# A change to a kernel

A Trainium2 kernel in raw Bass. Each change is traced through the code before it is run; then its result is given, and at the end why.

## The inputs

From the reference program:

~~~python
D_MODEL = 2048
BATCH = 1
SEQ = 256
DEPTH = 1
ATT_HEAD_DIM = 128
ATT_HEADS_PER_GROUP = 8
DILATION_GROUPS = ((128, 1), (512, 4), (2048, 16))
N_ATT_GROUPS = len(DILATION_GROUPS)
ATT_GROUP_WIDTH = ATT_HEADS_PER_GROUP * ATT_HEAD_DIM
ROPE_DIM = ATT_HEAD_DIM // 4
ROPE_THETA = 500000.0
ATT_BLOCK = 128
RET_HEADS = 8
RET_QK_DIM = D_MODEL // 16
RET_V_DIM = 2 * RET_QK_DIM
RET_CHUNK = 128
RET_ROT_BASE = 10000.0
N_EXPERT_GROUPS = 4
EXPERTS_PER_GROUP = 8
N_EXPERTS = N_EXPERT_GROUPS * EXPERTS_PER_GROUP
TOP_K = 2
EXPERT_HIDDEN = D_MODEL // 4
MOE_BLOCK = 128
ALPHA = (2.0 * DEPTH) ** 0.25
BETA = (8.0 * DEPTH) ** -0.25
LN_EPS = 1e-5
NEG_INF = -1e30
IN_SPLITS = (N_ATT_GROUPS * ATT_GROUP_WIDTH,) * 3 + (RET_HEADS * RET_QK_DIM,) * 2 + (RET_HEADS * RET_V_DIM,) * 2 + (D_MODEL,) * 2
IN_WIDTH = sum(IN_SPLITS)
kernel_name = "hybrid_dilated_attn_retention_hmoe_deepnorm"
_drawn_inputs = setup_inputs
def setup_inputs(seed: int = 0) -> dict:
    key = jax.random.key(seed)
    ks = jax.random.split(key, 17)
    f32 = jnp.float32
    L, D = DEPTH, D_MODEL
    nrm = lambda k, shape, scale: jax.random.normal(k, shape, f32) * scale
    return {
        "x": nrm(ks[0], (BATCH, SEQ, D), 1.0),
        "positions": jnp.broadcast_to(jnp.arange(SEQ, dtype=jnp.int32), (BATCH, SEQ)),
        "w_in": nrm(ks[1], (L, D, IN_WIDTH), D ** -0.5),
        "w_branch_attn": nrm(ks[2], (L, ATT_GROUP_WIDTH, D), ATT_GROUP_WIDTH ** -0.5),
        "w_branch_ret": nrm(ks[3], (L, RET_HEADS * RET_V_DIM, D), (RET_HEADS * RET_V_DIM) ** -0.5),
        "w_out": nrm(ks[4], (L, D, D), BETA * D ** -0.5),
        "ln1_scale": 1.0 + nrm(ks[5], (L, D), 0.02),
        "ln1_bias": nrm(ks[6], (L, D), 0.02),
        "w_group_router": nrm(ks[7], (L, D, N_EXPERT_GROUPS), D ** -0.5),
        "b_group_router": nrm(ks[8], (L, N_EXPERT_GROUPS), 0.01),
        "w_expert_router": nrm(ks[9], (L, N_EXPERT_GROUPS, D, EXPERTS_PER_GROUP), D ** -0.5),
        "b_expert_router": nrm(ks[10], (L, N_EXPERT_GROUPS, EXPERTS_PER_GROUP), 0.01),
        "w_expert_gate": nrm(ks[11], (L, N_EXPERTS, D, EXPERT_HIDDEN), D ** -0.5),
        "w_expert_up": nrm(ks[12], (L, N_EXPERTS, D, EXPERT_HIDDEN), D ** -0.5),
        "w_expert_down": nrm(ks[13], (L, N_EXPERTS, EXPERT_HIDDEN, D), BETA * EXPERT_HIDDEN ** -0.5),
        "ln2_scale": 1.0 + nrm(ks[14], (L, D), 0.02),
        "ln2_bias": nrm(ks[15], (L, D), 0.02),
    }
def setup_inputs(seed=0):
    import zlib
    import numpy as np
    out = dict(_drawn_inputs(seed))
    spreads = {}
    factors = {'b_group_router': 18.636, 'b_expert_router': 8.0, 'ln2_scale': 7.768, 'ln2_bias': 7.664}
    for name, (base, spread) in spreads.items():
        noise = np.random.default_rng([zlib.crc32(name.encode()), seed]).standard_normal(out[name].shape)
        drawn = base * np.exp(spread * noise) if base else spread * noise
        out[name] = __import__('jax').numpy.asarray(drawn.astype(out[name].dtype))
    for name, factor in factors.items():
        out[name] = (out[name] * factor).astype(out[name].dtype)
    return out
~~~

## The kernel

This version passes the check below. Parts that the changes do not touch are left out, as marked.

~~~python
import math
from contextlib import ExitStack
import numpy as np
import concourse.bass as bass
from concourse import mybir
F32 = mybir.dt.float32
F32R = mybir.dt.float32r
I32 = mybir.dt.int32
ALU = mybir.AluOpType
ACT = mybir.ActivationFunctionType
AX_X = mybir.AxisListType.X
P = 128
SEQ = 256
TOK = SEQ // P
D = 2048
KD = D // P
CH = 512
# ... lines 18 to 27 left out
NE, NGRP, EPG = 32, 4, 8
HID = 512
KH = HID // P
ROWS = 64
ASSIGN = SEQ * 2
MORE = ASSIGN // ROWS
ALPHA = 2.0 ** 0.25
# ... lines 35 to 90 left out
UNITS = 6
GU = 4
KB2 = KH // (UNITS - GU)
# ... lines 94 to 97 left out
PAIRS = 4
def place(kind, e):
    return 3 * e + (-1, 0, 4)[kind]
ORDER = sorted((place(kind, e), kind, e) for e in range(2 * PAIRS) for kind in range(3))
def loads_until(kind, k, parts):
    at = place(kind, k)
    return sum(1 for p, kd, _ in ORDER if p <= at and p % PAIRS == at % PAIRS and kd in parts)
LAST_PAIR = place(2, NE - 3) % PAIRS
MORE_PAIRS = (1, 2, 3)
ALL_LOADS = [[sum(1 for e in range(NE) for kind in range(3)
                  if (LAST_PAIR if (kind, e) == (2, NE - 1) else place(kind, e) % PAIRS) == q
                  and (c == 0 or kind < 2 or e >= NE - 2)) for c in range(2)] for q in range(PAIRS)]
EARLY = {14: (1, 0, 0), 30: (0, 0, 0)}
ROUTER_AT = (3, 4, 5, 6, 7, 8, 9)
WR_LOADS = 1 + NGRP + 2 * 2 + 2
Z_TURN = {10: 0, 18: 1, 26: 2}
Z_COPY = {n + 2: j for n, j in Z_TURN.items()}
Z_LOGIT = {n + 4: j for n, j in Z_TURN.items()}
CC_AT = 16
FILL = 7
# ... lines 118 to 127 left out
C_MASK = C_KS + 2 * TOK * HH
C_END = C_MASK + KEYS
# ... lines 130 to 137 left out
def constants():
    t = np.arange(P)
    first = np.zeros((P, C_END), np.float32)
    col = C_MASK
    for tile in range(TOK):
        q = tile * P + t[:, None]
        k = np.arange((tile + 1) * P)[None, :]
        for window, dilation in GROUPS:
            ok = (k <= q) & (q - k <= window) & ((q - k) % dilation == 0)
            first[:, col:col + k.size] = np.where(ok, 0.0, NEG)
            col += k.size
    first[:, C_ID:C_ID + P] = np.eye(P)
    first[:, C_TRI:C_TRI + P] = t[:, None] <= t[None, :]
    inv_a = 500000.0 ** (-np.arange(0, 2 * ROT_A, 2) / (2 * ROT_A))
    inv_r = 10000.0 ** (-np.linspace(0.0, 1.0, ROT_R))
    first[:, C_INV:C_INV + NI] = np.concatenate([inv_a, inv_r])
    gamma = 1.0 - 2.0 ** (-5.0 - np.arange(HEADS))
    n = (np.arange(TOK)[None, :] * P + t[:, None]).astype(np.float64)
    for half in range(2):
        for tile in range(TOK):
            for h in range(HH):
                at = (half * TOK + tile) * HH + h
                g = gamma[half * HH + h]
                first[:, C_QS + at] = g ** n[:, tile]
                first[:, C_KS + at] = g ** -n[:, tile] * DH ** -0.5
# ... lines 163 to 168 left out
    route[:, R_ROW] = t % ROWS
    route[:, R_ID:R_ID + P] = np.eye(P)
    return first, route
def build(nc, x, positions, w_in, w_branch_attn, w_branch_ret, w_out, ln1_scale, ln1_bias,
# ... lines 173 to 176 left out
    def at(name, kb, shape, dtype=F32):
        return nc.alloc_sbuf_tensor_at(name, [P, *shape], dtype, offset=base + int(kb * KB) // 32 * 32)
# ... lines 179 to 203 left out
    ON = at("ON", 203.2, [TOK, DH])
# ... lines 205 to 210 left out
    SUM = at("SUM", 206.8, [TOK])
    RS = at("RS", 206.85, [TOK])
    EPS = at("EPS", 207.75, [TOK])
    BST = at("BST", 206.9, [TOK, 6])
    MV = at("MV", 206.95, [TOK, 2])
# ... lines 216 to 232 left out
    Z = at("Z", 180, [TOK, D])
    XC = at("XC", 176, [TOK, CH])
    W = [at(f"W{q}", kb, [2, 8 * CH]) for q, kb in enumerate((112, 48, 144, 80))]
# ... lines 236 to 245 left out
    LSB = at("LSB", 202.05, [2, KD])
# ... lines 247 to 249 left out
    XG = at("XG", 44, [2 * CH])
# ... lines 251 to 254 left out
    NHF = at("NHF", 202.75, [TOK])
# ... lines 256 to 279 left out
    LATER = at("LATER", 41, [2, TOK, NE])
    AC = small("AC", [TOK, NE])
    CUM = small("CUM", [TOK, NE])
# ... lines 283 to 295 left out
    ITAB = small("ITAB", [MORE + 1], I32)
    XE = at("XE", 16, [2, KD, ROWS])
# ... lines 298 to 300 left out
    HT = at("HT", 30, [KH, ROWS])
    YH = at("YH", 32, [2 * CH], F32R)
    YL = at("YL", 36, [2 * CH], F32R)
    S1B = at("S1B", 24, [D])
    B1B = at("B1B", 32, [D])
    S2B = at("S2B", 112, [D])
    B2B = at("B2B", 120, [D])
    DIAG = at("DIAG", 40, [2, 2 * TOK, P])
    HIT = at("HIT", 40, [2, SEQ])
    HITW = at("HITW", 42, [2, SEQ])
    GS = at("GS", 31, [SEQ], F32R)
    YPR = at("YPR", 176, [2 * SEQ])
    WTR = at("WTR", 178, [2 * SEQ])
    BS2 = at("BS2", 199.75, [4, 6])
    MV2 = at("MV2", 200, [TOK, 2])
    VE2 = at("VE2", 200.1, [TOK])
    RSTD2 = at("RSTD2", 200.2, [TOK])
    PBASE = at("PBASE", 200.3, [1])
    WROW = at("WROW", 200.4, [1])
    WROWL = at("WROWL", 200.44, [1])
    GSL = at("GSL", 44, [SEQ], F32R)
# ... lines 322 to 329 stand in the diff
    PST, PNS = 0, NE
    def sem(name):
        return ctx.enter_context(nc.semaphore(name))
    raw_landed = [sem(f"raw_landed{i}") for i in range(RING)]
    hi_done, lo_done, tile_used = sem("hi_done"), sem("lo_done"), sem("tile_used")
    sums_read = sem("sums_read")
    x_landed = [sem(f"x_landed{q}") for q in range(4)]
    warm_ready = sem("warm_ready")
    pos_landed, c_landed, m_landed = sem("pos_landed"), sem("c_landed"), sem("m_landed")
    x_turned, x_high, x_low, red_done, trig_done = (sem("x_turned"), sem("x_high"), sem("x_low"),
                                                    sem("red_done"), sem("trig_done"))
    nat_ready, rotated, g_used = sem("nat_ready"), sem("rotated"), sem("g_used")
    turned, turn_read = sem("turned"), sem("turn_read")
    scored, masked, exped = sem("scored"), sem("masked"), sem("exped")
    p_turned, pt_act, pt_dve, o_done, o_norm = (sem("p_turned"), sem("pt_act"), sem("pt_dve"),
                                                sem("o_done"), sem("o_norm"))
    r_scored, r_masked, r_done, r_stats, r_rstd, r_norm, r_turned, r_read = (
        sem("r_scored"), sem("r_masked"), sem("r_done"), sem("r_stats"), sem("r_rstd"),
        sem("r_norm"), sem("r_turned"), sem("r_read"))
    b_high, b_low, m_ready, m_turned, m_read = (sem("b_high"), sem("b_low"), sem("m_ready"),
                                                sem("m_turned"), sem("m_read"))
    y_read, xc_landed, z_done = sem("y_read"), sem("xc_landed"), sem("z_done")
    m_high, m_low = sem("m_high"), sem("m_low")
    rc_landed, wr_landed, ln_stats, ln_rstd, nmr_ready = (
        sem("rc_landed"), sem("wr_landed"), sem("ln_stats"), sem("ln_rstd"), sem("nmr_ready"))
    router_ready, cc_sums, cc_read, z3_done, zt_turned, zt_read, lg_sums = (
        sem("router_ready"), sem("cc_sums"), sem("cc_read"), sem("z3_done"), sem("zt_turned"), sem("zt_read"),
        sem("lg_sums"))
    z_norm = sem("z_norm")
    placed, diag_ready, row_sums, row_read = sem("placed"), sem("diag_ready"), sem("row_sums"), sem("row_read")
    g_max, g_exp, v_diff, v_exp, assigned, counted, val_ready, row_done, table_ready = (
        sem("g_max"), sem("g_exp"), sem("v_diff"), sem("v_exp"), sem("assigned"), sem("counted"),
        sem("val_ready"), sem("row_done"), sem("table_ready"))
    sel_ready, gathered, xg_stored, xe_turned, xe_stored = (sem("sel_ready"), sem("gathered"), sem("xg_stored"),
                                                            sem("xe_turned"), sem("xe_stored"))
    members, ranked, xe_half, xe_first = sem("members"), sem("ranked"), sem("xe_half"), sem("xe_first")
    w_landed = [[sem(f"w_landed{q}_{c}") for c in range(2)] for q in range(PAIRS)]
    gu_used, d_used, w_ready = sem("gu_used"), sem("d_used"), sem("w_ready")
# ... lines 368 to 377 stand in the diff
    w_a_k = w_branch_attn.rearrange("l (k p) n -> p (l k) n", p=P)
    w_r_k = w_branch_ret.rearrange("l (k p) n -> p (l k) n", p=P)
    w_o_k = w_out.rearrange("l (k p) n -> p (l k) n", p=P)
    gate_w = w_expert_gate.rearrange("l e (j p k) h -> p (l e) j (k h)", p=P, k=KQ)
    up_w = w_expert_up.rearrange("l e (j p k) h -> p (l e) j (k h)", p=P, k=KQ)
    whole_down = w_expert_down.rearrange("l e (p k) d -> p (l e) (k d)", p=P)
    down_w = w_expert_down.rearrange("l e (p u b) d -> p (l e) u (b d)", u=UNITS - GU, b=KB2)
# ... lines 385 to 389 left out
    def split_high(act, tile, i, turn):
        act.wait_ge(raw_landed[i % RING], (turn + i // RING) * 16 + 16)
        act.wait_ge(tile_used, tile + 1)
        act.activation(WH[:, i % RING], RAW[:, i % RING], ACT.Copy).then_inc(hi_done, 1)
    def split_low(dve, tile, i):
        dve.wait_ge(hi_done, tile + 1)
        dve.tensor_tensor(WL[:, i % RING], RAW[:, i % RING], WH[:, i % RING].bitcast(F32),
                          ALU.subtract).then_inc(lo_done, 1)
    def multiply_tile(pe, tile, i, high, low, k0, bank, first, last):
        pe.wait_ge(lo_done, tile + RING + 1)
        for j in range(KT):
            for t in range(TOK):
                hs, ls = (s[:, k0 + j, t * P:(t + 1) * P] for s in (high, low))
                wh, wl = WH[:, i % RING, j], WL[:, i % RING, j]
                end = last and j == KT - 1
                pe.matmul(PS[:, bank + t], hs, wh, start=first and j == 0, stop=False)
# ... lines 406 to 409 left out
    def y_bank(last):
        return 0 if last else 2
# ... lines 412 to 415 left out
    def _(sp):
# ... lines 417 to 420 left out
        for half in range(2):
            for c, (_, _, col, step) in enumerate(CHUNKS):
                for i in range(TPC):
                    load_tile(sp, half * TILES + c * TPC + i, i,
                              w_in_k[:, KT * i:KT * i + KT, half * step + col:half * step + col + CH])
# ... lines 426 to 433 left out
        def load_block(kind, k, expert, c):
            q = place(kind, k) % PAIRS
            sp.dma_start(W[q][:, c], (gate_w, up_w)[c][:, bass.ds(expert, 1), kind, :]
                         .rearrange("p e n -> p (e n)")).then_inc(w_landed[q][c], 16)
        def load_first(item, k):
            sp.wait_ge(d_used, item * 2 - 2)
            for c in range(2):
                load_block(0, k, item, c)
        def load_second(item, k):
            sp.wait_ge(gu_used, item * GU + 2)
            for c in range(2):
                load_block(1, k, item, c)
        def load_down(item, k):
            q = place(2, k) % PAIRS
# ... lines 448 to 456 stand in the diff
                sp.dma_start(WSG[:].rearrange("p j (b g) -> p j b g", b=4),
                             w_group_router.rearrange("l (j p b) g -> p (l j) b g", p=P, b=4),
                             allow_slow_non_contiguous=True).then_inc(wr_landed, 16)
            elif m <= NGRP:
# ... lines 461 to 505 left out
        sp.dma_start(S1B[:], ln1_scale.broadcast_to((P, D))).then_inc(s1_landed, 16)
        sp.dma_start(B1B[:], ln1_bias.broadcast_to((P, D))).then_inc(s1_landed, 16)
# ... lines 508 to 516 left out
        with sp.Fori(1, NE // PAIRS - 1) as i:
            for k in range(PAIRS):
                load_first(i * PAIRS + k, k)
                load_second(i * PAIRS + k, k)
                load_down(i * PAIRS + (k - 1), (k - 1) % PAIRS)
        for e in range(NE - PAIRS, NE):
            load_first(e, e % PAIRS)
            load_second(e, e % PAIRS)
# ... lines 525 to 533 stand in the diff
        sp.wait_ge(table_ready, 1)
        n_more = sp.value_load(ITAB[0:1, MORE:MORE + 1], min_val=0, max_val=MORE)
        with sp.If(n_more > 0):
            with sp.Fori(0, MORE) as i:
                with sp.If(i < n_more):
                    sp.wait_ge(d_used, i * 2 + (NE + 1) * 2)
                    expert = sp.value_load(ITAB[0:1, bass.ds(i, 1)], min_val=0, max_val=NE - 1)
                    for kind in range(2):
                        for c in range(2):
                            sp.dma_start(W[MORE_PAIRS[kind]][:, c], (gate_w, up_w)[c][:, bass.ds(expert, 1), kind, :]
                                         .rearrange("p e n -> p (e n)")).then_inc(w_landed[MORE_PAIRS[kind]][c], 16)
                    sp.dma_start(W[MORE_PAIRS[2]][:].rearrange("p u n -> p (u n)"), whole_down[:, bass.ds(expert, 1), :]
                                 .rearrange("p e d -> p (e d)")).then_inc(w_landed[MORE_PAIRS[2]][0], 16)
        for n, (t, c0, width) in enumerate(PIECES):
            sp.wait_ge(rows_done, n + 1)
            sp.dma_start(out_rows[:, t, c0:c0 + width], Z[:, t, c0:c0 + width]).then_inc(stored, 16)
        sp.wait_ge(stored, 16 * len(PIECES))
    @block.tensor
    def _(pe):
        ident = CST[:, C_ID:C_ID + P]
        pe.sem_inc(gu_used, GU)
        pe.sem_inc(d_used, UNITS - GU)
# ... lines 556 to 590 left out
        def att_turn(half, h):
            pe.wait_ge(exped, half * HH + h + 1)
            for n in range(9):
                bank, col = (S0, n) if n < 3 else (S1 + (n - 3) // 4, (n - 3) % 4)
                mm = pe.transpose(PS[:, bank, col * P:(col + 1) * P], SM[:, n * P:(n + 1) * P], ident)
# ... lines 596 to 769 left out
        def gather(item):
# ... lines 771 to 773 left out
            for n in range(2):
                for t in range(TOK):
                    for m in range(2):
                        c0 = (2 * m + n) * CH
                        mm = pe.matmul(PS[m * ROWS:(m + 1) * ROWS, 2 + n], SEL[:, t], ZN[:, t, c0:c0 + CH],
# ... lines 779 to 788 left out
        def gate_up(item, k4, q, rows, more=False):
# ... lines 790 to 792 left out
            pair_q = MORE_PAIRS[q] if more else place(q, k4) % PAIRS
            for m in range(2):
                if more:
                    pe.wait_ge(w_landed[pair_q][m], item * 16 + 16 * (ALL_LOADS[pair_q][m] + 1 - NE))
                elif m == 0:
                    pe.wait_ge(w_landed[pair_q][0], item * 12 + (16 * loads_until(q, k4, (0, 1, 2)) - 12 * k4))
                else:
                    pe.wait_ge(w_landed[pair_q][1], item * 8 + (16 * loads_until(q, k4, (0, 1)) - 8 * k4))
            for j in range(KQ):
# ... lines 802 to 804 left out
                elif by_place:
                    pe.wait_ge(xe_stored, 1)
                for m in range(2):
                    mm = pe.matmul(PS[m * ROWS:(m + 1) * ROWS, 0], rows[:, k, 0:ROWS],
                                   W[pair_q][:, m, j * HID:(j + 1) * HID], start=k == 0, stop=k == KD - 1)
            mm.then_inc(gu_used, 2)
        def turn_hidden(item):
            for b in range(KH):
                mm = pe.transpose(PS[:, 1, b * ROWS:(b + 1) * ROWS],
                                  HB[0:ROWS].rearrange("p (c b) -> p b c", b=KH)[:, b],
                                  RC[0:ROWS, R_ID:R_ID + ROWS])
            mm.then_inc(h_turned, 1)
        def turn_hidden_more(item):
            pe.wait_ge(h_ready, item + 1)
            for b in range(KH):
                mm = pe.matmul(PS[:, 1, b * ROWS:(b + 1) * ROWS],
# ... lines 821 to 834 stand in the diff
                    pe.wait_ge(w_landed[pair_q][0], item * 16 + 16 * (ALL_LOADS[pair_q][0] + 1 - NE))
                elif b == 0:
                    pe.wait_ge(w_landed[pair_q][0], item * 12 + (16 * loads_until(2, k4, (0, 1, 2)) - 12 * k4))
# ... lines 838 to 848 stand in the diff
            for n in range(2):
                pe.wait_ge(added, item * 4 + (2 * t + n + 1))
                for part, y, ready in ((0, YH, y_act), (1, YL, y_dve)):
                    if t == 0:
                        pe.wait_ge(ready, item * 2 + (n + 1))
                    for m in range(2):
                        mm = pe.matmul(PS[:, 4 + 2 * n + m], GS[m * ROWS:(m + 1) * ROWS, t * P:(t + 1) * P],
                                       y[m * ROWS:(m + 1) * ROWS, n * CH:(n + 1) * CH],
                                       start=part == 0, stop=part == 1)
                mm.then_inc(spread, 1)
        def spread_last(item, t, n):
            last = item == NE - 1
            gs, parts = (GSL, (YHL, YLL)) if last else (GS, (YH, YL))
            for part in range(2):
                for m in range(2):
                    mm = pe.matmul(PS[:, last_bank(t, n) + m], gs[m * ROWS:(m + 1) * ROWS, t * P:(t + 1) * P],
                                   parts[part][m * ROWS:(m + 1) * ROWS, n * CH:(n + 1) * CH],
                                   start=part == 0 and not last, stop=part == 1 and last)
            mm.then_inc(spread, 1)
# ... lines 868 to 891 left out
        down(0, 0, range(KH), first=True)
        def ahead(i, k):
            k1, k2 = (k + 1) % PAIRS, (k + 2) % PAIRS
# ... lines 895 to 897 left out
            spread_rows(i, 0)
            gather(i + 3)
            gate_up(i + 2, k2, 1, take(k % 2))
            pe.wait_ge(added, i * 4 + 3)
            turn_rows(i + 3)
            down(i + 1, k1, range(KH))
            pe.wait_ge(xe_stored, (i + 4) * QS)
            spread_rows(i, 1)
        with pe.Fori(0, NE // PAIRS - 1) as four:
            for k in range(PAIRS):
                ahead(four * PAIRS + k, k)
        ahead(NE - 4, 0)
        pe.wait_ge(h_ready, NE - 1)
# ... lines 911 to 923 stand in the diff
        for t, n in ((0, 0), (0, 1), (1, 0)):
            spread_last(NE - 2, t, n)
        pe.wait_ge(g_ready, NE)
        for n in range(2):
# ... lines 928 to 930 left out
        for item in (NE - 2, NE - 1):
            spread_last(item, 1, 1)
        n_more = pe.value_load(ITAB[0:1, MORE:MORE + 1], min_val=0, max_val=MORE)
        with pe.If(n_more > 0):
            with pe.Fori(0, MORE) as i:
                with pe.If(i < n_more):
                    pe.wait_ge(y_dve, (i + NE) * 2)
                    gather(i + NE)
                    pe.wait_ge(added, (i + NE) * 4 + 2)
                    turn_rows(i + NE)
                    for q in range(QS):
                        gate_up(i + NE, 0, q, take(0), more=True)
                    turn_hidden_more(i + NE)
                    down(i + NE, 0, range(KH), more=True)
                    for t in range(TOK):
                        spread_rows(i + NE, t)
    @block.scalar
    def _(act):
# ... lines 949 to 951 left out
        def high_x(b):
            act.wait_ge(x_turned, b + 1)
            act.activation(XH[:, 2 * b:2 * b + 2].rearrange("p k n -> p (k n)"), PS[:, 2 + b % X_BANKS],
                           ACT.Copy).then_inc(x_high, 1)
        def read_chunk(half, c):
# ... lines 957 to 959 left out
            if c in NATS:
# ... lines 961 to 963 left out
                elif before:
                    act.wait_ge(g_used, half * len(GRS) + GRS.index(before[-1]) + 1)
                if kind == "gr":
                    act.activation(TH[:], src, ACT.Tanh, scale=0.5)
                act.activation(NAT[:], src, ACT.Copy).then_inc(nat_ready, 1)
            elif kind == "va":
                act.activation(VA[:, g], src, ACT.Copy).then_inc(sums_read, 1)
            elif kind == "vr":
                act.activation(VR[:, g], src, ACT.Copy).then_inc(sums_read, 1)
            else:
                dst = GT[:, half:half + 1, g // 2, :, (g % 2) * CH:(g % 2 + 1) * CH]
                act.activation(dst.rearrange("p o t n -> p (o t) n"), src, ACT.Tanh,
                               scale=0.5).then_inc(sums_read, 1)
        def read_turn(half, n, kind, a, t):
# ... lines 978 to 986 left out
            act.activation(dst, src, ACT.Copy).then_inc(turn_read, 1)
        def att_exp(half, h):
            act.wait_ge(masked, half * HH + h + 1)
            act.activation(SM[:, 0:NG * P], SM[:, 0:NG * P], ACT.Exp, bias=NM[:, 0:1],
                           accum_out=SUM[:, 0:1])
            act.activation(SM[:, NG * P:KEYS], SM[:, NG * P:KEYS], ACT.Exp, bias=NM[:, 1:2],
                           accum_out=SUM[:, 1:2]).then_inc(exped, 1)
        def att_pt(half, h):
            act.wait_ge(p_turned, half * HH + h + 1)
            act.activation(PT[:, NG * P:KEYS], PS[:, S1:S2 + 1].rearrange("p b n -> p (b n)")[:, 0:NG * SEQ],
                           ACT.Copy).then_inc(pt_act, 1)
        def ret_read(half, h):
            act.wait_ge(r_turned, half * HH + h + 1)
            act.activation(RT[:, half * 2 * HH + 2 * h:half * 2 * HH + 2 * h + 2].rearrange("p f n -> p (f n)"), PS[:, S2],
                           ACT.Copy).then_inc(r_read, 1)
        def branch_high(q):
            for k in (2 * q, 2 * q + 1):
                high, src = (OH[:, k], OT[:, k]) if k < HEADS else (RH[:, k - HEADS], RT[:, k - HEADS])
                act.activation(high, src, ACT.Copy).then_inc(b_high, 1)
# ... lines 1006 to 1034 left out
        def read_merged(j, t):
            act.wait_ge(m_turned, TOK * j + t + 1)
            act.activation(MT[:, 4 * j:4 * j + 4, t * P:(t + 1) * P],
                           PS[:, S0 + t].rearrange("p (b n) -> p b n", b=4),
                           ACT.Copy, scale=0.5).then_inc(m_read, 1)
        def merged_high(q):
            for k in (2 * q, 2 * q + 1):
                act.activation(MH[:, k], MT[:, k], ACT.Copy).then_inc(m_high, 1)
# ... lines 1043 to 1056 left out
        for n in range(OUT):
# ... lines 1058 to 1064 left out
            if n in Z_COPY:
# ... lines 1066 to 1068 left out
                for t in range(TOK):
                    act.activation(ZTJ[t][:], PS[:, 6 + t], ACT.Copy).then_inc(zt_read, 1)
        for t in range(TOK):
            act.wait_ge(zt_turned, 3 * TOK + t + 1)
            act.activation(ZT3[:, t], PS[:, 6 + t], ACT.Copy).then_inc(zt_read, 1)
        act.wait_ge(nmr_ready, 1)
        for t in range(TOK):
            act.activation(ZN[:, t], Z[:, t], ACT.Identity, bias=NMR[:, t:t + 1],
                           scale=RSTD1[:, t:t + 1]).then_inc(z_norm, 1)
# ... lines 1078 to 1081 left out
        def hidden_tanh(item):
            act.wait_ge(gu_used, item * GU + 2 * GU)
            if isinstance(item, int):
                act.wait_ge(scaled, 1)
            act.activation(TG[0:ROWS], PS[0:ROWS, 0], ACT.Tanh, scale=0.5).then_inc(tanh_done, 1)
        def rows_copy(item):
            for n in range(2):
                act.wait_ge(gathered, item * 2 + (n + 1))
                last = act.activation(XG[:, n * CH:(n + 1) * CH], PS[:, 2 + n], ACT.Copy)
            last.then_inc(xg_stored, 1)
        def rows_scaled(item, buf):
            first = isinstance(item, int) and item == 0
            if first:
# ... lines 1095 to 1097 left out
            for j in range(QS):
                for k in range(KQ):
                    if first and j == 0 and k == 4:
                        act.wait_ge(xe_turned, 1)
                    if first and j == 0 and k:
                        last.then_inc(xe_first, 1)
                    c0, at_k = k % 4 * P + j * ROWS, KQ * j + k
                    last = act.activation(XE[:, buf, at_k], PS[:, 4 + k // 4, c0:c0 + ROWS], ACT.Identity,
                                          bias=LSB[:, 1, at_k:at_k + 1], scale=LSB[:, 0, at_k:at_k + 1])
                last.then_inc(xe_stored, 1)
        def hidden_copy(item, ht=HT):
            act.wait_ge(h_turned, item + 1)
# ... lines 1110 to 1120 stand in the diff
            hidden_copy(item)
            rows_copy(item + 2)
            hidden_tanh(item + 1)
            rows_scaled(item + 2, buf)
            y_high(item)
# ... lines 1126 to 1132 left out
            ahead(2 * i + 1, 1)
            ahead(2 * i + 2, 0)
        ahead(NE - 3, 1)
        hidden_copy(NE - 2)
        hidden_tanh(NE - 1)
# ... lines 1138 to 1155 stand in the diff
                with act.If(i < n_more):
                    rows_copy(i + NE)
                    rows_scaled(i + NE, 0)
                    hidden_tanh(i + NE)
# ... lines 1160 to 1166 stand in the diff
        def angles(part):
            if part == 0:
                dve.wait_ge(c_landed, 16)
                dve.wait_ge(pos_landed, 16)
                dve.tensor_copy(POSF[:], POSI[:])
# ... lines 1172 to 1181 left out
            if part == 1:
                whole = 1.5 * 2.0 ** 23
                dve.tensor_scalar(TURN[:], TURN[:], whole, whole, ALU.add, ALU.subtract)
# ... lines 1185 to 1189 left out
            if part == 2:
# ... lines 1191 to 1204 left out
        def low_x(b):
            dve.wait_ge(x_high, b + 1)
            dve.tensor_tensor(XL[:, 2 * b:2 * b + 2].rearrange("p k n -> p (k n)"), PS[:, 2 + b % X_BANKS],
                              XH[:, 2 * b:2 * b + 2].rearrange("p k n -> p (k n)").bitcast(F32),
                              ALU.subtract).then_inc(x_low, 1)
        def rotate(half, c):
# ... lines 1211 to 1222 left out
            last = dve.tensor_tensor(nat[:, :, :, 0:2 * n], nat[:, :, :, 0:2 * n], tmp[:, :, :, 0:2 * n],
                                     ALU.add)
            if kind in ("qa", "ka"):
                last.then_inc(rotated, 1)
# ... lines 1227 to 1255 left out
        def att_norm(half, h):
            dve.wait_ge(o_done, half * HH + h + 1)
            for t in range(TOK):
                last = dve.tensor_scalar(ON[:, t], PS[:, S0, t * P:(t + 1) * P], RS[:, t:t + 1], None, ALU.mult)
            last.then_inc(o_norm, 1)
# ... lines 1261 to 1266 left out
        def ret_norm(half, h):
# ... lines 1268 to 1271 left out
            for t in range(TOK):
                last = dve.bn_aggr(MV[:, t], BST[:, t])
            last.then_inc(r_stats, 1)
# ... lines 1275 to 1282 left out
        def branch_low(q):
            for k in (2 * q, 2 * q + 1):
# ... lines 1285 to 1287 left out
                dve.tensor_tensor(low, src, high.bitcast(F32), ALU.subtract).then_inc(b_low, 1)
# ... lines 1289 to 1373 left out
        def merged_low(q):
            for k in (2 * q, 2 * q + 1):
                dve.wait_ge(m_high, k + 1)
                dve.tensor_tensor(ML[:, k], MT[:, k], MH[:, k].bitcast(F32), ALU.subtract).then_inc(m_low, 1)
# ... lines 1378 to 1431 left out
        dve.tensor_tensor(G4[:], LOG[:, :, 0:NGRP], over(GMX, NGRP), ALU.subtract).then_inc(g_max, 1)
# ... lines 1433 to 1450 left out
        dve.tensor_tensor(V2[:], V2[:], V1[:], ALU.subtract).then_inc(v_diff, 1)
# ... lines 1452 to 1454 left out
        for t in range(TOK):
            last = dve.tensor_tensor(CUM[:, t], LATER[:, 0, 0], LATER[:, 0, 1], ALU.add)
        last.then_inc(assigned, 1)
# ... lines 1458 to 1462 left out
        dve.wait_ge(s1_landed, 32)
# ... lines 1464 to 1524 left out
        dve.scalar_tensor_tensor(BLK[:], BLK[:], float(ROWS), RANK[:], ALU.mult, ALU.add)
# ... lines 1526 to 1529 left out
        for t in range(TOK):
            last = dve.scalar_tensor_tensor(Z[:, t], B1B[:], ALPHA, Z[:, t], ALU.mult, ALU.add)
        last.then_inc(scaled, 1)
# ... lines 1533 to 1545 left out
        for f, v in enumerate((YPOS, WT)):
            for n in range(2):
                for t in range(TOK):
                    last = dve.tensor_scalar(DIAG[:, f, TOK * n + t], ident, v[:, n, t:t + 1], None, ALU.mult)
        last.then_inc(diag_ready, 1)
# ... lines 1551 to 1561 left out
        def hidden(item):
            dve.wait_ge(tanh_done, item + 1)
            dve.scalar_tensor_tensor(SG[0:ROWS], TG[0:ROWS], 1.0, PS[0:ROWS, 0], ALU.add, ALU.mult)
            dve.drain()
            dve.scalar_tensor_tensor(HB[0:ROWS], SG[0:ROWS], 0.5, PS[ROWS:2 * ROWS, 0], ALU.mult,
                                     ALU.mult).then_inc(h_ready, 1)
        def row_weights(item, wrow=WROW):
            dve.drain()
            dve.tensor_scalar(PBASE[:], PBASE[:], float(ROWS), None, ALU.add)
            dve.drain()
            dve.tensor_scalar(HIT[:].rearrange("p n t -> p (n t)"), YPR[:], PBASE[:, 0:1], None, ALU.is_equal)
            dve.drain()
            dve.tensor_tensor(HITW[:].rearrange("p n t -> p (n t)"), HIT[:].rearrange("p n t -> p (n t)"),
                              WTR[:], ALU.mult)
            dve.drain()
            dve.tensor_reduce(wrow[:], HITW[:].rearrange("p n t -> p (n t)"), AX_X, ALU.add).then_inc(w_ready, 1)
        def row_tokens(item, gs=GS):
            dve.drain()
            dve.tensor_tensor(gs[:], HIT[:, 0], HIT[:, 1], ALU.add).then_inc(g_ready, 1)
        def y_low(item, last=False):
            for n in range(2):
                dve.wait_ge(y_act, item * 2 + (n + 1))
                dve.scalar_tensor_tensor((YLL if last else YL)[:, n * CH:(n + 1) * CH], PS[:, y_bank(last) + n],
# ... lines 1585 to 1607 stand in the diff
            dve.wait_ge(row_sums, f + 1)
            dve.tensor_copy(rows[:], PS[:, 6 + f]).then_inc(row_read, 1)
        select_next(3)
        dve.wait_ge(row_done, 1)
        dve.tensor_copy(ITAB[0:1, 0:MORE + 1], PS[0:1, 6, 0:MORE + 1]).then_inc(table_ready, 1)
        dve.tensor_scalar(PBASE[:], RC[:, R_ROW:R_ROW + 1], float(-ROWS), None, ALU.add)
        hidden(1)
        row_weights(0)
        row_tokens(0)
        with dve.Fori(0, NE - 4) as i:
            y_low(i)
            add_rows(i, 0)
            select_next(i + 4)
            hidden(i + 2)
# ... lines 1622 to 1641 stand in the diff
                with dve.If(i < n_more):
                    select_next(i + NE)
                    hidden(i + NE)
                    row_weights(i + NE)
                    row_tokens(i + NE)
                    y_low(i + NE)
                    for t in range(TOK):
# ... lines 1649 to 1671 stand in the diff
        pool.memset(EPS[:], LN_EPS)
        pool.drain()
        def rstd(var, tmp, dst, half_neg, wait, value, done):
            pool.wait_ge(wait, value)
            pool.tensor_tensor(tmp, var, EPS[:, 0:tmp.shape[1]], ALU.add)
            pool.drain()
            pool.tensor_tensor(dst, tmp, half_neg, ALU.pow).then_inc(done, 1)
        for half in range(2):
            for h in range(HH):
                rstd(MV[:, :, 1], VE[:], RSTD[:], HALFN[:], r_stats, half * HH + h + 1, r_rstd)
        pool.wait_ge(ln_stats, 1)
        pool.tensor_tensor(RSTD1[:], VE1[:], NHF[:], ALU.pow).then_inc(ln_rstd, 1)
# ... lines 1684 to 1693 stand in the diff
        "w_expert_up", "w_expert_down", "ln2_scale", "ln2_bias"]
def kernel(**inputs):
    import numpy as _np
    import concourse.bacc as _bacc
# ... lines 1698 to 1701 left out
    first, route = constants()
    both = [(n, _np.ascontiguousarray(inputs[n])) for n in _INS] + [("first", first), ("route", route)]
# ... lines 1704 to 1706 left out
    args.append(nc.dram_tensor("out_dram", (1, SEQ, D), _mybir.dt.float32, kind="ExternalOutput").ap())
# ... lines 1708 to 1710 left out
~~~

## The check

Each version is built for the chip and then run in the instruction-level simulator with its race detector on. The run must end, and the outputs must be finite and agree with the reference within bounds. A version can fail by a data race, a semaphore race, a deadlock, NaN or inf, wrong values, a read of memory that it has not written, or a refusal by the build. The simulator fills memory that was never written with NaN and refuses most reads of bytes that still belong to an earlier tile.

## Change 1, to the kernel above

~~~diff
--- before.py
+++ after.py
@@ -322,8 +322,9 @@
     HTL = at("HTL", 45, [KH, ROWS])
     YHL = at("YHL", 16, [2 * CH], F32R)
     YLL = at("YLL", 20, [2 * CH], F32R)
-    JUNK = at("JUNK", 16, [D])
-    SUMS = at("SUMS", 201.6, [3])
+    JUNK = at("JUNK", 128, [D])
+    ZC = [at("ZC0", 136, [D]), at("ZC1", 16, [D])]
+    SUMS = at("SUMS", 201.6, [TOK, 4])
     PS = ctx.enter_context(nc.psum_tensor("PS", [P, 8, CH], F32))
     S0, S1, S2, TB = 4, 5, 6, 7
     PL = 2 * P
@@ -368,10 +369,12 @@
     tanh_done, h_ready, h_turned, ht_ready = sem("tanh_done"), sem("h_ready"), sem("h_turned"), sem("ht_ready")
     y_act, y_dve, g_ready, spread, added = (sem("y_act"), sem("y_dve"), sem("g_ready"),
                                             sem("spread"), sem("added"))
-    s1_landed, s2_landed, scaled, c_stats, c_rstd, rows_done, stored = (
-        sem("s1_landed"), sem("s2_landed"), sem("scaled"), sem("c_stats"), sem("c_rstd"),
+    s1_landed, s2_landed, scaled, c_rstd, rows_done, stored = (
+        sem("s1_landed"), sem("s2_landed"), sem("scaled"), sem("c_rstd"),
         sem("rows_done"), sem("stored"))
-    a_steps, a_stats, z_more = sem("a_steps"), sem("a_stats"), sem("z_more")
+    a_steps, a_mean, a_stats, z_more, first_half, last_landed = (
+        sem("a_steps"), sem("a_mean"), sem("a_stats"), sem("z_more"), sem("first_half"),
+        sem("last_landed"))
     x_rows = x.rearrange("b (t p) d -> p (b t) d", p=P)
     out_rows = out.rearrange("b (t p) d -> p (b t) d", p=P)
     w_in_k = w_in.rearrange("l (k p) n -> p (l k) n", p=P)
@@ -448,9 +451,6 @@
             sp.wait_ge(gu_used, item * GU + 2 * GU)
             sp.dma_start(W[q][:].rearrange("p u n -> p (u n)"), whole_down[:, bass.ds(item, 1), :]
                          .rearrange("p e d -> p (e d)")).then_inc(w_landed[q][0], 16)
-        def load_down_halves(expert, q):
-            for u in range(2):
-                sp.dma_start(W[q][:, u], down_w[:, expert, u, :]).then_inc(w_landed[q][u], 16)
         def load_router(m):
             if m == 0:
                 sp.wait_ge(tile_used, T2 + RING)
@@ -525,9 +525,14 @@
             if e < NE - 1:
                 load_down(e - 1, (e - 1) % PAIRS)
         sp.wait_ge(gu_used, NE * GU)
-        load_down_halves(NE - 2, place(2, NE - 2) % PAIRS)
+        for u in range(2):
+            q = place(2, NE - 2) % PAIRS
+            sp.dma_start(W[q][:, u], down_w[:, NE - 2, u, :]).then_inc(w_landed[q][u], 16)
         sp.wait_ge(d_used, (NE - 1) * 2)
-        load_down_halves(NE - 1, LAST_PAIR)
+        sp.dma_start(W[LAST_PAIR][:, 0], down_w[:, NE - 1, 0, :]).then_inc(w_landed[LAST_PAIR][0], 16)
+        for b in range(KB2):
+            sp.dma_start(W[LAST_PAIR][:, 1, b * D:(b + 1) * D],
+                         down_w[:, NE - 1, 1, b * D:(b + 1) * D]).then_inc((w_landed[LAST_PAIR][1], last_landed)[b], 16)
         sp.wait_ge(gu_used, NE * GU + 2)
         sp.dma_start(S2B[:], ln2_scale.broadcast_to((P, D))).then_inc(s2_landed, 16)
         sp.dma_start(B2B[:], ln2_bias.broadcast_to((P, D))).then_inc(s2_landed, 16)
@@ -821,14 +826,14 @@
                                HB[0:ROWS].rearrange("p (c b) -> p b c", b=KH)[:, b],
                                RC[0:ROWS, R_ID:R_ID + ROWS], start=True, stop=True)
             mm.then_inc(h_turned, 1)
-        def down(item, k4, blocks, first=False, halves=False, last=False, more=False):
-            pair_q = MORE_PAIRS[2] if more else LAST_PAIR if last else place(2, k4) % PAIRS
+        def down(item, k4, blocks, first=False, halves=False, more=False):
+            pair_q = MORE_PAIRS[2] if more else place(2, k4) % PAIRS
             for b in blocks:
                 if b == 0:
                     pe.wait_ge(ht_ready, item + 1)
-                    if not first and not last:
+                    if not first:
                         pe.wait_ge(y_dve, item * 2)
-                if halves or last:
+                if halves:
                     if b % KB2 == 0:
                         pe.wait_ge(w_landed[pair_q][b // KB2], 16 * ALL_LOADS[pair_q][b // KB2])
                 elif b == 0 and more:
@@ -838,11 +843,37 @@
                 for n in range(2):
                     for m in range(2):
                         col = (b % KB2) * D + (2 * m + n) * CH
-                        mm = pe.matmul(PS[m * ROWS:(m + 1) * ROWS, y_bank(last) + n], (HTL if last else HT)[:, b],
+                        mm = pe.matmul(PS[m * ROWS:(m + 1) * ROWS, y_bank(False) + n], HT[:, b],
                                        W[pair_q][:, b // KB2, col:col + CH], start=b == 0,
                                        stop=b == KH - 1)
                 if b % KB2 == KB2 - 1:
                     mm.then_inc(d_used, 1)
+        def down_last():
+            item = NE - 1
+            pe.wait_ge(ht_ready, item + 1)
+            for b in range(KH):
+                u = b // KB2
+                if b == 0:
+                    pe.wait_ge(w_landed[LAST_PAIR][0], 16 * ALL_LOADS[LAST_PAIR][0])
+                elif b == KB2:
+                    pe.wait_ge(w_landed[LAST_PAIR][1], 16 * ALL_LOADS[LAST_PAIR][1])
+                elif b == KH - 1:
+                    pe.wait_ge(last_landed, 16)
+                for n in range(2):
+                    for m in range(2):
+                        col = (b % KB2) * D + (2 * m + n) * CH
+                        mm = pe.matmul(PS[m * ROWS:(m + 1) * ROWS, y_bank(True) + n], HTL[:, b],
+                                       W[LAST_PAIR][:, u, col:col + CH], start=b == 0, stop=b == KH - 1)
+                    if b == KH - 1 and n == 0:
+                        mm.then_inc(first_half, 1)
+                if b % KB2 == KB2 - 1:
+                    mm.then_inc(d_used, 1)
+        def spread_third_last(n, at):
+            for part, y in ((0, YH), (1, YL)):
+                for m in range(2):
+                    mm = pe.matmul(PS[:, at + m], GS[m * ROWS:(m + 1) * ROWS, P:2 * P],
+                                   y[m * ROWS:(m + 1) * ROWS, n * CH:(n + 1) * CH], start=part == 0, stop=part == 1)
+            mm.then_inc(spread, 1)
         def spread_rows(item, t):
             if t == 0:
                 pe.wait_ge(g_ready, item + 1)
@@ -911,13 +942,16 @@
         gate_up(NE - 1, 3, 0, take(1))
         turn_hidden(NE - 2)
         spread_rows(NE - 3, 0)
+        spread_third_last(0, 2)
         gate_up(NE - 1, 3, 1, take(1))
-        spread_rows(NE - 3, 1)
+        pe.wait_ge(added, (NE - 3) * 4 + 4)
+        spread_third_last(1, 6)
+        pe.wait_ge(added, (NE - 3) * 4 + 5)
         down(NE - 2, 2, (0, 1), halves=True)
         pe.wait_ge(h_ready, NE)
         turn_hidden(NE - 1)
         down(NE - 2, 2, (2, 3), halves=True)
-        down(NE - 1, 3, range(KH), last=True)
+        down_last()
         pe.wait_ge(g_ready, NE - 1)
         pe.wait_ge(y_dve, (NE - 1) * 2)
         pe.wait_ge(added, (NE - 3) * 4 + 6)
@@ -1110,11 +1144,16 @@
             act.activation(ht[:].rearrange("p b n -> p (b n)"), PS[:, 1, 0:KH * ROWS],
                            ACT.Copy).then_inc(ht_ready, 1)
         def y_high(item, last=False):
-            act.wait_ge(d_used, (item + 2) * (UNITS - GU))
+            if last:
+                act.wait_ge(first_half, 1)
+            else:
+                act.wait_ge(d_used, (item + 2) * (UNITS - GU))
             act.wait_ge(w_ready, item + 1)
             if not last and (not isinstance(item, int) or item):
                 act.wait_ge(spread, item * 4)
             for n in range(2):
+                if last and n:
+                    act.wait_ge(d_used, (item + 2) * (UNITS - GU))
                 act.activation((YHL if last else YH)[:, n * CH:(n + 1) * CH], PS[:, y_bank(last) + n], ACT.Copy,
                                scale=(WROWL if last else WROW)[:, 0:1]).then_inc(y_act, 1)
         def ahead(item, buf):
@@ -1138,18 +1177,27 @@
         hidden_copy(NE - 1, HTL)
         y_high(NE - 2)
         y_high(NE - 1, last=True)
-        def second_stats(run):
-            act.activation(JUNK[:], Z[:, 1], ACT.Copy, accum_out=SUMS[:, 0:1]).then_inc(a_steps, 1)
-            act.wait_ge(a_steps, 3 * run + 1)
-            act.activation(SUMS[:, 1:2], SUMS[:, 0:1], ACT.Copy, scale=-1.0 / D)
-            act.activation(MV2[:, 1, 0:1], SUMS[:, 0:1], ACT.Copy, scale=1.0 / D).then_inc(a_steps, 1)
-            act.wait_ge(a_steps, 3 * run + 2)
-            act.activation(JUNK[:], Z[:, 1], ACT.Square, bias=SUMS[:, 1:2],
-                           accum_out=SUMS[:, 2:3]).then_inc(a_steps, 1)
-            act.wait_ge(a_steps, 3 * run + 3)
-            act.activation(MV2[:, 1, 1:2], SUMS[:, 2:3], ACT.Copy, scale=1.0 / D).then_inc(a_stats, 1)
-        act.wait_ge(added, NE * 4 + 2)
-        second_stats(0)
+        def row_stats(run, t):
+            step = (run * TOK + t) * 4
+            sums = SUMS[:, t]
+            for n in range(2):
+                if not run:
+                    act.wait_ge(added, NE * 4 - 4 + 4 * t + 2 * n)
+                z, junk = (s.rearrange("p (m n c) -> p n m c", m=2, n=2)[:, n] for s in (Z[:, t], JUNK[:]))
+                act.activation(junk, z, ACT.Copy, accum_out=sums[:, n:n + 1]).then_inc(a_steps, 1)
+                if n == 0:
+                    act.wait_ge(a_steps, step + 1)
+                    act.activation(sums[:, 2:3], sums[:, 0:1], ACT.Copy, scale=-1.0 / D).then_inc(a_steps, 1)
+            act.wait_ge(a_steps, step + 3)
+            act.activation(MV2[:, t, 0:1], sums[:, 1:2], ACT.Identity, bias=sums[:, 2:3],
+                           scale=-1.0 / D).then_inc(a_mean, 1)
+            act.wait_ge(a_mean, run * TOK + t + 1)
+            act.activation(JUNK[:], Z[:, t], ACT.Square, bias=MV2[:, t, 0:1],
+                           accum_out=sums[:, 3:4]).then_inc(a_steps, 1)
+            act.wait_ge(a_steps, step + 4)
+            act.activation(MV2[:, t, 1:2], sums[:, 3:4], ACT.Copy, scale=1.0 / D).then_inc(a_stats, 1)
+        for t in range(TOK):
+            row_stats(0, t)
         n_more = act.value_load(ITAB[0:1, MORE:MORE + 1], min_val=0, max_val=MORE)
         with act.If(n_more > 0):
             with act.Fori(0, MORE) as i:
@@ -1160,7 +1208,8 @@
                     hidden_copy(i + NE)
                     y_high(i + NE)
             act.wait_ge(z_more, 1)
-            second_stats(1)
+            for t in range(TOK):
+                row_stats(1, t)
     @block.vector
     def _(dve):
         dve.memset(SM[:, 0:P + CH], 0.0).then_inc(warm_ready, 1)
@@ -1585,23 +1634,19 @@
                                          (WROWL if last else WROW)[:, 0:1],
                                          (YHL if last else YH)[:, n * CH:(n + 1) * CH].bitcast(F32), ALU.mult,
                                          ALU.subtract).then_inc(y_dve, 1)
+        def add_half(item, t, n, at):
+            dve.wait_ge(spread, item * 4 + (2 * t + n + 1))
+            z = Z[:, t].rearrange("p (m n c) -> p n m c", m=2, n=2)[:, n]
+            dve.tensor_tensor(z, PS[:, at:at + 2], z, ALU.add).then_inc(added, 1)
         def add_rows(item, t):
             for n in range(2):
-                dve.wait_ge(spread, item * 4 + (2 * t + n + 1))
-                z = Z[:, t].rearrange("p (m n c) -> p n m c", m=2, n=2)[:, n]
-                dve.tensor_tensor(z, PS[:, 4 + 2 * n:6 + 2 * n], z, ALU.add).then_inc(added, 1)
+                add_half(item, t, n, 4 + 2 * n)
         def add_last(t):
             for n in range(2):
                 dve.wait_ge(spread, NE * 4 - 4 + (2 * t + n) + (1 if t and n else 0))
                 z = Z[:, t].rearrange("p (m n c) -> p n m c", m=2, n=2)[:, n]
                 at = last_bank(t, n)
                 dve.tensor_tensor(z, PS[:, at:at + 2], z, ALU.add).then_inc(added, 2)
-        def first_stats():
-            dve.drain()
-            for j in range(4):
-                dve.bn_stats(BS2[:, j], Z[:, 0, j * CH:(j + 1) * CH])
-            dve.drain()
-            dve.bn_aggr(MV2[:, 0], BS2[:].rearrange("p j s -> p (j s)")).then_inc(c_stats, 1)
         dve.sem_inc(added, 2)
         hidden(0)
         for f, rows in enumerate((YPR, WTR)):
@@ -1622,20 +1667,25 @@
             row_weights(i + 1)
             add_rows(i, 1)
             row_tokens(i + 1)
-        for i in (NE - 4, NE - 3):
-            y_low(i)
-            add_rows(i, 0)
-            hidden(i + 2)
-            row_weights(i + 1)
-            add_rows(i, 1)
-            row_tokens(i + 1)
+        y_low(NE - 4)
+        add_rows(NE - 4, 0)
+        hidden(NE - 2)
+        row_weights(NE - 3)
+        add_rows(NE - 4, 1)
+        row_tokens(NE - 3)
+        y_low(NE - 3)
+        add_rows(NE - 3, 0)
+        add_half(NE - 3, 1, 0, 2)
+        row_weights(NE - 2)
+        hidden(NE - 1)
+        add_half(NE - 3, 1, 1, 6)
+        row_tokens(NE - 2)
         row_weights(NE - 1, WROWL)
         row_tokens(NE - 1, GSL)
         y_low(NE - 2)
         y_low(NE - 1, last=True)
         for t in range(TOK):
             add_last(t)
-        first_stats()
         n_more = dve.value_load(ITAB[0:1, MORE:MORE + 1], min_val=0, max_val=MORE)
         with dve.If(n_more > 0):
             with dve.Fori(0, MORE) as i:
@@ -1649,23 +1699,21 @@
                         add_rows(i + NE, t)
             dve.drain()
             dve.sem_inc(z_more, 1)
-            first_stats()
-            dve.wait_ge(a_stats, 2)
+            dve.wait_ge(a_stats, 2 * TOK)
         dve.drain()
         dve.wait_ge(s2_landed, 32)
         for t in range(TOK):
-            if t:
-                dve.wait_ge(a_stats, 1)
+            dve.wait_ge(a_mean, t + 1)
             for h in range(2):
                 cols = slice(h * 2 * CH, (h + 1) * 2 * CH)
-                dve.scalar_tensor_tensor(Z[:, t, cols], Z[:, t, cols], MV2[:, t, 0:1], S2B[:, cols],
-                                         ALU.subtract, ALU.mult)
+                dve.scalar_tensor_tensor(ZC[t][:, cols], Z[:, t, cols], MV2[:, t, 0:1], S2B[:, cols],
+                                         ALU.add, ALU.mult)
             dve.drain()
             dve.wait_ge(c_rstd, t + 1)
             for tile, c0, width in PIECES:
                 if tile == t:
                     cols = slice(c0, c0 + width)
-                    dve.scalar_tensor_tensor(Z[:, t, cols], Z[:, t, cols], RSTD2[:, t:t + 1], B2B[:, cols],
+                    dve.scalar_tensor_tensor(Z[:, t, cols], ZC[t][:, cols], RSTD2[:, t:t + 1], B2B[:, cols],
                                              ALU.mult, ALU.add).then_inc(rows_done, 1)
     @block.gpsimd
     def _(pool):
@@ -1684,10 +1732,9 @@
         pool.wait_ge(table_ready, 1)
         n_more = pool.value_load(ITAB[0:1, MORE:MORE + 1], min_val=0, max_val=MORE)
         with pool.If(n_more > 0):
-            pool.wait_ge(c_stats, 2)
-            pool.wait_ge(a_stats, 2)
+            pool.wait_ge(a_stats, 2 * TOK)
         for t in range(TOK):
-            rstd(MV2[:, t:t + 1, 1], VE2[:, t:t + 1], RSTD2[:, t:t + 1], NHF[:, t:t + 1], (c_stats, a_stats)[t], 1, c_rstd)
+            rstd(MV2[:, t:t + 1, 1], VE2[:, t:t + 1], RSTD2[:, t:t + 1], NHF[:, t:t + 1], a_stats, t + 1, c_rstd)
     ctx.close()
 _INS = ["x", "positions", "w_in", "w_branch_attn", "w_branch_ret", "w_out", "ln1_scale", "ln1_bias",
         "w_group_router", "b_group_router", "w_expert_router", "b_expert_router", "w_expert_gate",
~~~

### Trace

1. The hunks in order.
 - Buffers: `JUNK` moves to 128 KB, new `ZC0` is at 136 and `ZC1` at 16 (8 KiB each), and `SUMS` becomes `[TOK, 4]`.
 - Semaphores: `c_stats` goes; `a_mean`, `first_half` and `last_landed` arrive.
 - SP: `load_down_halves` is inlined, and the last item's second half is cut in two.
 - PE: `down_last` replaces `down(..., last=True)`; `spread_third_last` writes banks 2,3 and 6,7.
 - ACT: `y_high(last)` waits `first_half`; `row_stats` replaces `second_stats`.
 - DVE: new `add_half`, a reordered tail, and a final norm through `ZC`. Pool: waits only `a_stats`.

2. Bytes. `W` pairs are 32 KiB at 112, 48, 144 and 80, so `JUNK` (128-136) and `ZC0` (136-144) lie in `W[0]` half 1. Is `W[0]` still in use? Its last load is place(0,31)=92, 92%4=0, read by `gate_up(NE-1, 3, 0)`. ACT writes `JUNK` only after `added` reaches 124. That needs spreads which PE issues after that gate_up, and matmuls complete in order. The more path uses `MORE_PAIRS` 1, 2, 3, never `W[0]`. `S2B` and `B2B` end at 128. No overlap is left live.

3. `ZC1` (16-24) covers `XE`, `YHL` and `YLL`. DVE writes it after `add_last(1)`, whose wait on `spread` covers the last PE read of `YHL`/`YLL`. In the more path, `added` and `a_stats` 4 come after the last `XE` reads. `SUMS` takes 32 bytes from 206432, up to 206464; whatever lies just above is in left-out lines. `PBASE`, `WROW` and `LSB` are clear of it.

4. Loads. LAST_PAIR = 91%4 = 3. SP waits `d_used` 62 = 2 + 2*30, so item 29's down has released `W[3]`. `w_landed[3][1]` still gets one increment for item 31, so `ALL_LOADS` still counts correctly. `last_landed` gets 16. Slice `b*D:(b+1)*D` of 4096 columns matches `down_w`'s (b d) order. `down_last` waits half 0 at b=0, block 2 at b=2 and `last_landed` at b=3, so each block is landed before its matmul.

5. `down_last` writes banks 0 and 1. Bank 0's last reader is `hidden(31)`, covered by PE's `pe.wait_ge(h_ready, NE)`; bank 1's is `hidden_copy(31)`, covered by `ht_ready` 32. `d_used` still rises twice, to 66. `first_half` sits on the n=0, m=1 matmul of b=3, the last write to bank 0. ACT then reads bank 0 while PE writes bank 1: different banks. ACT reads bank 1 only after `d_used` (31+2)*2 = 66. DVE's `y_low` follows `y_act` 63 and 64. No same-bank pair overlaps.

6. Third-last spread. Before item 29, `added` is 2+116 = 118 and `spread` is 116. `spread_rows(29, 0)` takes `spread` to 118 and waits `y_act` and `y_dve` up to 60. Are banks 2,3 then free for `spread_third_last(0, 2)`? Their readers are `y_high(29)` and `y_low(29)`, finished by those very waits. `rows_copy(31)` precedes `y_high(29)` on ACT's FIFO. They are free. `spread` becomes 119, which is what `add_half(29,1,0,2)` waits for (116+3).

7. `spread_third_last(1, 6)` follows `added` 120, meaning t=0, n=1 has read banks 6,7. `spread` becomes 120, matching `add_half(29,1,1,6)`. `down(30)` rewrites banks 2,3 after `added` 121, when the first half-add has read them. The retained wait for 122 precedes `spread_last`, so the unseen `last_bank` map meets finished adds as before.

8. Does the new DVE order deadlock? `hidden(31)` now comes before the last half-add and needs `tanh_done` 32. ACT's `hidden_tanh(31)` needs `gu_used` 132 from the second `gate_up(31)`, which stands ahead of PE's new waits, plus `hidden_copy(30)`, fed by `turn_hidden(30)`, earlier still. PE's waits for 120 and 121 are met by DVE instructions ahead of `hidden(31)`; `h_ready` 32 needs `hidden(31)` only. There is no cycle.

9. Reused operands. `row_weights(30)` overwrites `WROW` after `y_low(29)`, which waited `y_act` 60, so ACT has read it. `row_tokens(30)` rewrites `GS` after `add_half(...,6)` saw `spread` 120. `HIT` survives to `row_tokens(30)`, since `row_weights(31)` comes later and begins with a drain. `YH` is rewritten after `spread` 120; `YL` after `y_act` 61. `HB` in `hidden(31)` follows `h_turned` 31 through ACT. Each closes.

10. `row_stats(0, t)`. `add_last` raises `added` by 2: 124, 126, 128, 130. ACT's waits, 124+4t+2n, are those four numbers. The half views (m n c) match the added columns, so while DVE writes the other half ACT reads disjoint bytes. `a_steps` per row: copy 1, scale 2, copy 3, square 4; the waits are step+1, +3, +4, with step 0, 4, 8, 12 over two runs. Each `SUMS` read follows its writer's completion, and `JUNK` is rewritten by Square only after step+3.

11. Arithmetic. `sums[2]` = -s0/D; MV2 mean = -s1/D + sums[2] = -mean. Square with that bias gives the centred square; its sum over D is the variance. DVE now uses `ALU.add`, matching the sign. The accumulator sums the whole free extent, so the `[P,2,512]` view gives one sum. Identity takes a pointer bias and an immediate scale, both legal.

12. Final norm. DVE reads `MV2[:, t, 0]` after `a_mean` t+1 and writes `ZC[t]`, leaving `Z` to ACT's Square. It writes `Z` only after `c_rstd` t+1, which follows Pool's `a_stats` t+1, which follows Square. The drain orders `ZC` write and read.

13. More path. Does ACT's first run read `Z` while extra items add to it? Those adds need ACT's later `hidden_tanh`, and Square was awaited by step+4. Run 1 follows `z_more`; DVE and Pool wait `a_stats` 4, so stale means from run 0 are never used. The removed `c_stats` waits are replaced by these.

14. Weighing. The riskiest new accesses are bank 2,3 spreading, closed by the `y_dve` wait of `spread_rows` and `added` 121, and the early bank 0 read, closed by `first_half`. The printed lines show no fault; what remains is the unseen neighbour of `SUMS`. The forecast is a pass.

Verdict before the run: it passes the check (chance of passing: 88 in 100).

### Result

The version passed the check. It also gave the right result on a Trainium2 chip.

## Why change 1 passed

A near version failed with a semaphore race:

~~~text
SemaphoreRace: PE (I-8071) waits for semaphore $194 w_landed3_1 >= 272, which can be met by SP (I-1189) (incremented it to 272) and also by SP (I-1190) (incremented it to 288): on hardware the wait may pass after either.
~~~

From that version to this one:

~~~diff
--- before.py
+++ after.py
@@ -108,5 +108,4 @@
                   if (LAST_PAIR if (kind, e) == (2, NE - 1) else place(kind, e) % PAIRS) == q
                   and (c == 0 or kind < 2 or e >= NE - 2)) for c in range(2)] for q in range(PAIRS)]
-ALL_LOADS[LAST_PAIR][1] += 1
 EARLY = {14: (1, 0, 0), 30: (0, 0, 0)}
 ROUTER_AT = (3, 4, 5, 6, 7, 8, 9)
@@ -374,6 +373,7 @@
         sem("s1_landed"), sem("s2_landed"), sem("scaled"), sem("c_rstd"),
         sem("rows_done"), sem("stored"))
-    a_steps, a_mean, a_stats, z_more, first_half = (
-        sem("a_steps"), sem("a_mean"), sem("a_stats"), sem("z_more"), sem("first_half"))
+    a_steps, a_mean, a_stats, z_more, first_half, last_landed = (
+        sem("a_steps"), sem("a_mean"), sem("a_stats"), sem("z_more"), sem("first_half"),
+        sem("last_landed"))
     x_rows = x.rearrange("b (t p) d -> p (b t) d", p=P)
     out_rows = out.rearrange("b (t p) d -> p (b t) d", p=P)
@@ -533,5 +533,5 @@
         for b in range(KB2):
             sp.dma_start(W[LAST_PAIR][:, 1, b * D:(b + 1) * D],
-                         down_w[:, NE - 1, 1, b * D:(b + 1) * D]).then_inc(w_landed[LAST_PAIR][1], 16)
+                         down_w[:, NE - 1, 1, b * D:(b + 1) * D]).then_inc((w_landed[LAST_PAIR][1], last_landed)[b], 16)
         sp.wait_ge(gu_used, NE * GU + 2)
         sp.dma_start(S2B[:], ln2_scale.broadcast_to((P, D))).then_inc(s2_landed, 16)
@@ -856,6 +856,8 @@
                 if b == 0:
                     pe.wait_ge(w_landed[LAST_PAIR][0], 16 * ALL_LOADS[LAST_PAIR][0])
-                elif u:
-                    pe.wait_ge(w_landed[LAST_PAIR][1], 16 * (ALL_LOADS[LAST_PAIR][1] + b - (KH - 1)))
+                elif b == KB2:
+                    pe.wait_ge(w_landed[LAST_PAIR][1], 16 * ALL_LOADS[LAST_PAIR][1])
+                elif b == KH - 1:
+                    pe.wait_ge(last_landed, 16)
                 for n in range(2):
                     for m in range(2):
~~~

The easiest place to break is the last item's second half, now loaded by two DMAs that SP issues back to back. `down_last` must use the first piece at `b == KB2` and the second at `b == KH - 1`. The line that holds is `(w_landed[LAST_PAIR][1], last_landed)[b]`: each piece has its own semaphore.

Recount of `ALL_LOADS[3][1]`: for `c` = 1 these are eight first-part (`kind` 0) and eight second-part (`kind` 1) loads of `up_w`, and with one down load they make 17. PE therefore waits 16*17 = 272 on `w_landed[3][1]`, and 16 on `last_landed`.

In the near version both pieces incremented `w_landed[LAST_PAIR][1]`, and the count was raised to 18. At b=2 PE waited 16*(18+2-3) = 272, at b=3 288. The message says 272 on `w_landed3_1` can be met by SP I-1189 or I-1190; it prints no source lines, but the sixteen earlier up loads bring that semaphore to 256, so the increments to 272 and 288 are the two pieces.

The rule is in the Trainium skill's DMA page: engines finish independently, and with two DMAs in flight on one semaphore the later one's partial completions can fill the count before the earlier has landed. PE could then multiply stale weights; that outcome on a chip is not run. Before the change, each half had one DMA and its own semaphore.

The trace in hindsight. Step 4 decided the load: "still gets one increment for item 31" gives 17 loads and 272, and "`last_landed` gets 16" covers the other piece. It did not say why one semaphore for both pieces would fail, and step 14 ranked the PSUM banks as riskier, so the near version's danger was closed without being named.

Step 3 left the bytes above `SUMS` open and step 7 the unseen `last_bank`; the passing check shows no fault from either in that run. Nothing printed says whether the extra-items path of step 13 was taken.

To carry over. When one DMA is split into pieces that are consumed separately while both may be in flight, check that each piece has its own semaphore. A lower threshold on a shared one does not show which piece landed.
